# A change to a kernel

A Trainium2 kernel in Tile for eight cores. Each change is traced through the code before it is run; then its result is given, and at the end why.

## The inputs

From the reference program:

~~~python
D_MODEL = 1024
BATCH = 1
SEQ = 128
DEPTH = 1
DEC_BATCH = 1
DEC_SEQ = 512
PAST_LEN = 256
GRID_W = 64
POS_BASE = 10000.0
EPS = 1e-6
HG_HEADS = 4
HG_DK = 128
HG_DV = 128
HG_WIDTH = HG_HEADS * HG_DV
HG_CHUNK = 16
SG_GROUPS = 4
SG_WIDTH = 512
SG_GROUP_DIM = SG_WIDTH // SG_GROUPS
SG_CHUNK = 128
POOL_WINDOWS = (2, 4, 8, 16)
POOL_WIDTH = 512
POOL_GROUP_DIM = POOL_WIDTH // len(POOL_WINDOWS)
N_BRANCH = 3
IN_COLS = 5 * HG_WIDTH + 2 * SG_WIDTH + POOL_WIDTH + N_BRANCH * D_MODEL
D_FF = 2816
CONV_WIDTH = 3
N_MOD = 6
kernel_name = "hybrid_hgrn2_sgmlp_pool_diffusion_step"
_drawn_inputs = setup_float32
def setup_float32(seed: int = 0) -> dict:
    key = jax.random.key(0)
    ks = jax.random.split(key, 32)
    f32 = jnp.float32
    nrm = lambda k, shape, s: jax.random.normal(k, shape, f32) * s
    D = D_MODEL
    return {
        'x_prompt': nrm(ks[0], (BATCH, SEQ, D), 1.0),
        'x_sample': nrm(ks[1], (DEC_BATCH, DEC_SEQ, D), 1.0),
        'c': nrm(ks[2], (DEC_BATCH, D), 1.0),
        'state_hgrn': nrm(ks[3], (DEC_BATCH, DEPTH, 2, HG_HEADS, HG_DK, HG_DV), 0.5),
        'c_ctx': nrm(ks[4], (D,), 1.0),
        'norm_mix': 1.0 + nrm(ks[5], (DEPTH, D), 0.05),
        'norm_ffn': 1.0 + nrm(ks[6], (DEPTH, D), 0.05),
        'w_ada': nrm(ks[7], (DEPTH, D, N_MOD * D), 0.5 * D ** -0.5),
        'b_ada': nrm(ks[8], (DEPTH, N_MOD * D), 0.02),
        'w_in': nrm(ks[9], (DEPTH, D, IN_COLS), D ** -0.5),
        'lb_logits': nrm(ks[10], (DEPTH, 2, HG_WIDTH), 0.5),
        'hg_norm': 1.0 + nrm(ks[11], (DEPTH, HG_DV), 0.05),
        'w_branch_hg': nrm(ks[12], (DEPTH, HG_WIDTH, D), HG_WIDTH ** -0.5),
        'w_branch_sg': nrm(ks[13], (DEPTH, SG_WIDTH, D), SG_WIDTH ** -0.5),
        'w_branch_pool': nrm(ks[14], (DEPTH, POOL_WIDTH, D), POOL_WIDTH ** -0.5),
        'w_out': nrm(ks[15], (DEPTH, D, D), D ** -0.5),
        'sg_norm': 1.0 + nrm(ks[16], (DEPTH, SG_WIDTH), 0.05),
        'sg_w': nrm(ks[17], (DEPTH, SG_GROUPS, SG_CHUNK, SG_CHUNK), SG_CHUNK ** -0.5),
        'sg_b': 1.0 + nrm(ks[18], (DEPTH, SG_GROUPS, SG_CHUNK), 0.1),
        'pool_w': nrm(ks[19], (DEPTH, len(POOL_WINDOWS), POOL_GROUP_DIM, POOL_GROUP_DIM), POOL_GROUP_DIM ** -0.5),
        'pool_scale': 1.0 + nrm(ks[20], (DEPTH, POOL_WIDTH), 0.1),
        'ffn_up': nrm(ks[21], (DEPTH, D, 2 * D_FF), D ** -0.5),
        'ffn_conv_w': nrm(ks[22], (DEPTH, CONV_WIDTH, 2 * D_FF), CONV_WIDTH ** -0.5),
        'ffn_conv_b': nrm(ks[23], (DEPTH, 2 * D_FF), 0.02),
        'ffn_down': nrm(ks[24], (DEPTH, D_FF, D), D_FF ** -0.5),
        'final_norm': 1.0 + nrm(ks[25], (D,), 0.05),
    }
def setup_float32(seed=0):
    import zlib
    import numpy as np
    out = dict(_drawn_inputs(seed))
    spreads = {}
    factors = {'state_hgrn': 25.202,
     'norm_ffn': 4.078,
     'hg_norm': 8.0,
     'sg_norm': 8.0,
     'sg_b': 5.271,
     'pool_scale': 4.014,
     'ffn_conv_b': 8.0}
    for name, (base, spread) in spreads.items():
        noise = np.random.default_rng([zlib.crc32(name.encode()), seed]).standard_normal(out[name].shape)
        drawn = base * np.exp(spread * noise) if base else spread * noise
        out[name] = __import__('jax').numpy.asarray(drawn.astype(out[name].dtype))
    for name, factor in factors.items():
        out[name] = (out[name] * factor).astype(out[name].dtype)
    return out
def setup_inputs():
    return {k: jnp.asarray(v).astype(jnp.bfloat16) for k, v in setup_float32(0).items()}
~~~

## The kernel

This version passes the check below. Parts that the changes do not touch are left out, as marked.

~~~python
import numpy as np
import ml_dtypes
import concourse.bass as bass
from concourse import mybir
F32 = mybir.dt.float32
BF = mybir.dt.bfloat16
U16 = mybir.dt.uint16
I32 = mybir.dt.int32
AF = mybir.ActivationFunctionType
ALU = mybir.AluOpType
G8 = [list(range(8))]
D = 1024
EPS = 1e-6
NLEV = 7
def input_shard_spec():
    return {}
def _consts():
    bf = ml_dtypes.bfloat16
    t = np.arange(128)
    s_, t_ = np.meshgrid(t, t, indexing="ij")
    T = np.zeros((NLEV + 2, 128, 128), np.float32)
    M = np.zeros((6, 128, 32), np.uint16)
    for lv in range(NLEV):
        B = 128 >> lv
        m = (t_ // B) * B + B // 2 - 1
        right = (t_ % B) >= B // 2
        T[lv] = np.where(right, (s_ > m) & (s_ <= t_), (s_ > t_) & (s_ <= m))
    T[NLEV] = s_ <= t_
    T[NLEV + 1] = s_ > t_
    u, v = np.meshgrid(np.arange(32), np.arange(32), indexing="ij")
    for n, B in enumerate((32, 16, 8, 4, 2)):
        M[n] = np.tile((u // B == v // B) & (u % B < B // 2) & (v % B >= B // 2), (4, 1))
    M[5] = np.tile(u == v, (4, 1))
# ... lines 34 to 44 left out
        def full(n):
            a = np.zeros((n, n), np.float32)
            for q in range(n):
                lo, hi = max(q - w // 2, 0), min(q + w // 2, n)
                a[lo:hi, q] = 1.0 / (hi - lo)
                a[q, q] -= 1.0
            return a
# ... lines 52 to 62 left out
def kernel(tc, ins, outs):
# ... lines 64 to 67 left out
    c_id = nc.inline_tensor(np.eye(128).astype(ml_dtypes.bfloat16))
    sp = nc.sync.partition_id()
    vp = nc.vector.partition_id()
    toff = (nc.tensor.partition_id() % 2) * 256
    V, A, P, T = nc.vector, nc.scalar, nc.gpsimd, nc.tensor
    NT, NM = (NLEV + 2) * 128, 6 * 32
    SET6 = "natural_log_exp_and_others"
    def dep(a, b, sync=False):
        tc.add_manual_dep(a.ins, b.ins.name, mybir.DependencyInfo(
            mybir.DependencyClass.Sync if sync else mybir.DependencyClass.NoSync, mybir.DependencyReason.DATA),
            reason="order")
    last = {}
    def load(out, in_, after=None, eng=None):
        eng = eng or nc.sync
        i = eng.dma_start(out=out, in_=in_)
        if id(eng) in last:
            dep(i, last[id(eng)])
        last[id(eng)] = i
        if after is not None:
            dep(i, after, True)
        return i
    import contextlib
    st = contextlib.ExitStack()
    with st:
# ... lines 92 to 98 left out
        xo = p0.tile([80, D], BF, name="xo")
        pos_t = p0.tile([80, D], BF, name="pos_t")
        rowsA = cp.tile([16, 128], BF, name="rowsA")
        idt = cp.tile([128, 128], BF, name="idt")
        load(xo[0:64, :], ins["x_sample"][0].rearrange("(j r i) d -> r j i d", j=4, r=8)[
            bass.ds(sp, 1), :, :, :].rearrange("a j i d -> (a j) i d"))
        load(xo[64:80, :], ins["x_prompt"][0][bass.ds(sp * 16, 16), :])
        load(pos_t[:], c_pos[bass.ds(sp, 1), :, :].rearrange("a p f -> p (a f)"))
        load(rowsA[0:8, :], ins["c_ctx"].rearrange("(a b) -> a b", b=128), eng=nc.scalar)
        load(rowsA[8:16, :], ins["c"][0].rearrange("(a b) -> a b", b=128), eng=nc.scalar)
        load(idt[:], c_id[:, :], eng=nc.scalar)
        pre6 = A.preload_act_table_set(SET6)
        dep(pre6, last[id(nc.scalar)])
        wada_v = ins["w_ada"][0].rearrange("(k p) c -> p k c", p=128)
        wadaA = wp.tile([128, 8, 256], BF, name="wadaA")
        load(wadaA[:], wada_v[:, :, bass.ds(sp * 256, 256)])
        badaA = cp.tile([1, 256], BF, name="badaA")
        load(badaA[:], ins["b_ada"][:, bass.ds(sp * 256, 256)])
        rows = cp.tile([64, 128], BF, name="rows")
        RO = {}
# ... lines 119 to 125 left out
        NR = r0
        win = ins["w_in"][0].rearrange("(k p) c -> p k c", p=128)
        wf = wp.tile([128, 8, 128], BF, name="wf")
        wq = wp.tile([128, 8, 128], BF, name="wq")
        wi = wp.tile([128, 8, 320], BF, name="wi")
        wg = wp.tile([128, 8, 512], BF, name="wg")
        hs = sp // 2
        ds_ = sp % 2
        load(wf[:], win[:, :, bass.ds(hs * 128 + ds_ * 512 + 512, 128)])
        CA = cp.tile([128, NT + NM + 128 + 768], U16, name="CA")
        Tt = CA[:, 0:NT].bitcast(BF).rearrange("p (l f) -> p l f", f=128)
        Mt = CA[:, NT:NT + NM].rearrange("p (l f) -> p l f", f=32)
        causal = CA[:, NT + NM:NT + NM + 128].bitcast(BF)
        bandt = CA[:, NT + NM + 128:].bitcast(BF).rearrange("p (l f) -> p l f", f=128)
        load(wq[:], win[:, :, bass.ds(hs * 128, 128)])
        load(wi[:, :, 0:128], win[:, :, bass.ds(hs * 128 + 1536, 128)])
        ones = cp.tile([128, 128], BF, name="ones")
        V.memset(ones[:], 1.0)
        eps = cp.tile([128, 1], F32, name="eps")
        V.memset(eps[:], EPS)
        def gather(src, dst, pat="R p f -> S p R f"):
            with tc.collective(replica_groups=G8, shared_outs=[dst], sems=1) as cc:
                inc = cc.remote_dma_broadcast_einops(dst, src, remote_sem=cc.sems[0], repeat=pat)
                cc.wait_inc(cc.sems[0], inc, acquire=[dst])
        def a2a(src, dst, pat="R p S f -> S p R f"):
            with tc.collective(replica_groups=G8, shared_outs=[dst], sems=1) as cc:
                inc = cc.remote_dma_broadcast_einops(dst, src, remote_sem=cc.sems[0], rearrange=pat)
                cc.wait_inc(cc.sems[0], inc, acquire=[dst])
        def bc(ap, n):
            return ap.unsqueeze(2).to_broadcast([ap.shape[0], ap.shape[1], n])
        vec = cp.tile([128, 64], F32, name="vec")
        hT_own = None
        xT = wk.tile([128, 8, 80], F32, name="xT")
        hT = wk.tile([128, 8, 640], BF, name="hT", tag="hT")
        cw = cp.tile([128, 6, 4], F32, name="cw")
        wsT = cp.tile([128, 128], BF, name="wsT")
        bcol = cp.tile([128, 1], F32, name="bcol")
        modA = wk.tile([128, 2, 8, 2], F32, name="modA")
        modB = wk.tile([128, 4, 8, 2], F32, name="modB")
        sc = wk.tile([128, 8, 2], BF, name="sc")
        A1 = wk.tile([128, 8, 2], F32, name="A1")
        xf = wk.tile([80, D], BF, name="xf")
        xgr = [p0.tile([128, 8, 328 - 8 * h], BF, name=f"xg{h}") for h in range(2)]
        xgs = [t[:, :, 0:320].rearrange("p r (k t) -> p r k t", k=4) for t in xgr]
        xhTs = [wk.tile([128, 328 - 8 * h], BF, name=f"xhT{h}") for h in range(2)]
        with tc.psum_pool(name="ps0", bufs=1) as ps0:
            pr = ps0.tile([128, 16], BF, name="pr")
            T.transpose(pr[:], rowsA[:], idt[:16, :16])
            vc = wk.tile([128, 16], F32, name="vc")
            ivc = V.tensor_copy(vc[:], pr[:])
            ec = wk.tile([128, 16], F32, name="ec")
# ... lines 177 to 185 left out
            sq = p0.tile([80, D], BF, name="sq")
            ss = wk.tile([80, 1], F32, name="ss")
# ... lines 188 to 191 left out
            xh = p0.tile([80, D], BF, name="xh")
            pm = ps0.tile([128, 2, 2], F32, name="pm")
            for m in range(2):
                for k in range(8):
                    T.matmul(pm[:, m, :], lhsT=wadaA[:, k, m * 128:m * 128 + 128], rhs=sc[:, k, :], start=k == 0, stop=False)
                T.matmul(pm[:, m, :], lhsT=badaA[:, m * 128:m * 128 + 128], rhs=ones[0:1, 0:2], start=False, stop=True)
            pmf = pm[:].rearrange("p m s -> p (m s)")
            V.tensor_copy(xhTs[0][:, 320:324], pmf)
            V.tensor_tensor(xhTs[0][:, 324:328], pmf, xhTs[0][:, 320:324], op=ALU.subtract)
            for h in range(2):
                V.tensor_scalar(xh[:, h * 512:h * 512 + 512], xf[:, h * 512:h * 512 + 512], ss[:], None, op0=ALU.mult)
                px = ps0.tile([128, 4, 80], BF, name=f"px{h}")
                for k in range(4):
                    ipx = T.transpose(px[:, k, :], xh[:, (h * 4 + k) * 128:(h * 4 + k + 1) * 128], idt[:80, :80])
                ixh = V.tensor_copy(xhTs[h][:, 0:320], px[:].rearrange("p k t -> p (k t)"))
                gather(xhTs[h][:], xgr[h][:])
            pv = ps0.tile([128, 64], BF, name="pv")
            i_ = T.transpose(pv[:, :NR], rows[:NR, :], idt[:NR, :NR])
            dep(i_, ipx)
            wt0 = ps0.tile([128, 512], F32, name="wt0")
            for _ in range(7):
                i_ = T.matmul(wt0[:], lhsT=idt[:], rhs=wadaA[:].rearrange("p a c -> p (a c)")[:, bass.ds(toff, 512)], start=True, stop=True)
                dep(i_, ipx)
            prev = i_
            ivec = V.tensor_copy(vec[:, :NR], pv[:, :NR])
# ... lines 217 to 220 left out
            for k in range(8):
# ... lines 222 to 226 left out
                A.activation(hT[:, k, 512:640].rearrange("p (r i) -> p r i", r=8), xg[:, :, k % 4, 64:80],
                             AF.Identity, scale=A1[:, k, 0:1], bias=modA[:, 0, k, 0:1])
            load(CA[:, 0:NT + NM + 128], c_all[bass.ds(sp, 1), :, 0:NT + NM + 128].rearrange("a p f -> p (a f)"), after=mods_i[1])
            for k_, off in enumerate((2560, 3072, 3584)):
                load(wi[:, :, 128 + 64 * k_:192 + 64 * k_], win[:, :, bass.ds(sp * 64 + off, 64)])
            s0 = cp.tile([128, 128], BF, name="s0")
            load(s0[:], ins["state_hgrn"].rearrange("b l e h k v -> (b l e h) k v")[
                bass.ds(ds_ * 4 + hs, 1), :, :].rearrange("a k v -> k (a v)"))
            load(CA[:, NT + NM + 128:], c_all[bass.ds(sp, 1), :, NT + NM + 128:].rearrange("a p f -> p (a f)"))
            load(wg[:, :, 384:512], win[:, :, bass.ds(hs * 128 + 2048, 128)])
            for gi in (2, 0, 1):
                load(wg[:, :, gi * 128:gi * 128 + 128], win[:, :, bass.ds(sp * 128 + 4096 + gi * 1024, 128)])
            wadaB = wp.tile([128, 8, 512], BF, name="wadaB")
            sgw = cp.tile([128, 128], BF, name="sgw")
            load(sgw[:], ins["sg_w"][0][bass.ds(hs, 1), :, :].rearrange("a t s -> t (a s)"))
            rows2 = cp.tile([1, 128], BF, name="rows2")
            load(rows2[:], ins["sg_b"][0][bass.ds(hs, 1), :])
            vgain = cp.tile([128, 64], BF, name="vgain")
            load(vgain[:], ins["sg_norm"][0][bass.ds(sp * 64, 64)].partition_broadcast(128))
            crows = cp.tile([4, 704], BF, name="crows")
            cwv = ins["ffn_conv_w"][0].rearrange("w (a c) -> w a c", a=2)
            load(crows[0:3, :].rearrange("w (a c) -> w a c", a=2), cwv[:, :, bass.ds(sp * 352, 352)])
            load(crows[3:4, :].rearrange("w (a c) -> w a c", a=2),
                 ins["ffn_conv_b"].rearrange("w (a c) -> w a c", a=2)[:, :, bass.ds(sp * 352, 352)])
        sq_st.close()
        s2 = contextlib.ExitStack()
        p2 = s2.enter_context(tc.sbuf_pool(name="p2", bufs=1, reuse_waits="tile"))
        o_snd = wk.tile([128, 8, 80], BF, name="o_snd")
        o_rcv = wk.tile([128, 8, 80], BF, name="o_rcv")
        sg_snd = wk.tile([64, 8, 80], BF, name="sg_snd")
        sg_rcv = wk.tile([64, 8, 80], BF, name="sg_rcv")
        pz_snd = wk.tile([128, 8, 128], BF, name="pz_snd")
        pz_rcv = wk.tile([128, 8, 128], BF, name="pz_rcv")
        P.memset(pz_snd[64:128, :, 48:128], 0.0)
        g_snd = wk.tile([128, 3, 8, 80], BF, name="g_snd")
        thg = wk.tile([128, 3, 8, 80], BF, name="thg")
        hgate = wk.tile([128, 4, 80], F32, name="hgate")
        merged = wk.tile([128, 8, 80], BF, name="merged")
        A2 = wk.tile([128, 8, 2], F32, name="A2")
        wsg = wb.tile([64, 8, D], BF, name="wsg")
        wpl = wb.tile([64, 8, 128], BF, name="wpl")
        wbp = wb.tile([128, 4, D], BF, name="wbp")
        wbh = wb.tile([128, 4, D], BF, name="wbh")
        wo = wb.tile([128, 8, D], BF, name="wo")
        wu = wp.tile([128, 8, 2, 352], BF, name="wu")
        wd = wp.tile([128, 3, D], BF, name="wd")
        with tc.psum_pool(name="psX", bufs=1) as psX, tc.psum_pool(name="psB", bufs=2) as psB:
            zf = psX.tile([128, 5, 128], F32, name="zf", tag="x")
            zqs = psB.tile([128, 512], F32, name="zqs", tag="w")
            zqp = psB.tile([128, 128], F32, name="zqp", tag="w")
            for h in range(2):
# ... lines 278 to 282 left out
                for k in range(h * 4, h * 4 + 4):
                    for j in range(5):
                        i_ = T.matmul(zf[:, j, :], lhsT=hT[:, k, j * 128:j * 128 + 128], rhs=wf[:, k, :],
                                      start=k == 0 and j in (0, 4), stop=k == 7 and j in (3, 4))
                        dep(i_, prev)
                        prev = i_
            eq = p2.tile([128, 640], F32, name="eq")
# ... lines 290 to 292 left out
            e = p2.tile([128, 5, 128], F32, name="e")
# ... lines 294 to 297 left out
            L = p2.tile([128, 5, 128], F32, name="L")
            A.activation(L[:], e[:], AF.Ln, bias=1.0)
            Lb = p2.tile([128, 5, 128], BF, name="Lb")
            iLb = V.tensor_copy(Lb[:], L[:])
            f = p2.tile([128, 5, 128], F32, name="f")
            A.activation(f[:], L[:], AF.Exp, scale=-1.0)
            ktok = p2.tile([128, 5, 128], BF, name="ktok")
            V.tensor_tensor(ktok[:], e[:], f[:], op=ALU.mult)
            A.activation(eq[:], eq[:], AF.Exp, scale=-1.0)
            PM = p2.tile([128, 2, 640], BF, name="PM")
            q1 = vp % 2
            def slot(e_, lo, hi):
                return PM[:, bass.ds(e_, 1), lo:hi].rearrange("p a t -> p (a t)")
            for src, lo, hi in ((zqs, 0, 512), (zqp, 512, 640)):
                V.scalar_tensor_tensor(slot(1 - q1, lo, hi), src[:], float(128 ** -0.5), eq[:, lo:hi], op0=ALU.mult, op1=ALU.mult)
            pk = psB.tile([128, 5, 128], BF, name="pk", tag="w")
            for j in range(5):
                T.transpose(pk[:, j, :], ktok[:, j, :], idt[:])
            V.tensor_copy(slot(q1, 0, 640), pk[:].rearrange("p j t -> p (j t)"))
            Eall = p2.tile([128, NLEV + 1, 640], BF, name="Eall")
            Ev = []
            for l0, l1 in ((0, 4), (4, 8)):
                Dp = psB.tile([128, 4, 128], F32, name="Dp", tag="d")
                for lv in range(l0, l1):
                    if lv < NLEV:
                        T.matmul(Dp[:, lv - l0, :], lhsT=Lb[:, 4, :], rhs=Tt[:, lv, :], start=True, stop=True)
                    else:
                        T.matmul(Dp[:, lv - l0, :], lhsT=Tt[:, NLEV + 1, :], rhs=Lb[:, 4, :], start=True, stop=True)
                A.activation(Eall[:, l0:l1, 512:640], Dp[:], AF.Exp, scale=-1.0)
            Wc = p2.tile([128, 5, 32], BF, name="Wc")
            V.memset(Wc[:], 0.0)
            def blocks(dst, g0, g1):
                for j in range(5):
                    for b in range(4):
                        c0 = j * 128 + b * 32
                        T.matmul(dst[b * 32:b * 32 + 32, j, :], lhsT=g0[:, c0:c0 + 32], rhs=g1[:, c0:c0 + 32], start=True, stop=True)
            X = psX.tile([128, 5, 128], F32, name="X", tag="x")
            for lv in range(NLEV):
                B = 128 >> lv
                Dp = psB.tile([128, 4, 128], F32, name="Dp", tag="d")
                for j in range(4):
                    T.matmul(Dp[:, j, :], lhsT=Lb[:, j, :], rhs=Tt[:, lv, :], start=True, stop=True)
                E = Eall[:, lv, :]
# ... lines 341 to 346 left out
                if lv < 2:
                    for j in range(5):
                        for o in range(0, 128, B):
                            c0 = j * 128 + o
                            T.matmul(X[o:o + B, j, o:o + B], lhsT=Gt[:, c0:c0 + B], rhs=Gt[:, c0:c0 + B], start=True, stop=True)
                else:
                    W = psB.tile([128, 5, 32], F32, name="W", tag="w")
                    blocks(W, Gt, Gt)
                    V.copy_predicated(Wc[:], Mt[:, lv - 2, :].unsqueeze(1).to_broadcast([128, 5, 32]), W[:])
                if lv == 1:
                    Dp = psB.tile([128, 4, 128], F32, name="Dp", tag="d")
                    for j in range(4):
                        T.matmul(Dp[:, j, :], lhsT=Tt[:, NLEV + 1, :], rhs=Lb[:, j, :], start=True, stop=True)
                    kend = p2.tile([128, 5, 128], BF, name="kend")
                    A.activation(Eall[:, NLEV, 0:512], Dp[:].rearrange("p j t -> p (j t)"), AF.Exp, scale=-1.0)
                    V.tensor_tensor(kend[:].rearrange("p j t -> p (j t)"), Eall[:, NLEV, :], ktok[:].rearrange("p j t -> p (j t)"), op=ALU.mult)
                    pdc = psB.tile([128, 5, 2], F32, name="pdc", tag="w")
                    for j in range(5):
                        T.matmul(pdc[:, j, :], lhsT=Lb[:, j, :], rhs=ones[:, 0:2], start=True, stop=True)
                    dec = p2.tile([128, 10], F32, name="dec")
                    A.activation(dec[:], pdc[:].rearrange("p j s -> p (j s)"), AF.Exp, scale=-1.0)
                if lv == 4:
                    Dp = psB.tile([128, 4, 128], F32, name="Dp", tag="d")
                    for j in range(4):
                        T.matmul(Dp[:, j, :], lhsT=Lb[:, j, :], rhs=Tt[:, NLEV, :], start=True, stop=True)
                    qpre = p2.tile([128, 4, 128], BF, name="qpre")
                    A.activation(qpre[:], Dp[:], AF.Exp, scale=-1.0)
                    V.tensor_tensor(qpre[:].rearrange("p j t -> p (j t)"), qpre[:].rearrange("p j t -> p (j t)"), slot(1 - q1, 0, 512), op=ALU.mult)
                if lv == 2:
                    W = psB.tile([128, 5, 32], F32, name="W", tag="w")
                    blocks(W, PM[:, 0, :], PM[:, 1, :])
                    V.copy_predicated(Wc[:], Mt[:, 5, :].unsqueeze(1).to_broadcast([128, 5, 32]), W[:])
                    Ssb = p2.tile([128, 5, 128], BF, name="Ssb")
                    V.tensor_tensor(Ssb[:], X[:], causal.unsqueeze(1).to_broadcast([128, 5, 128]), op=ALU.mult)
            for b in range(4):
                V.tensor_copy(Ssb[b * 32:b * 32 + 32, :, b * 32:b * 32 + 32], Wc[b * 32:b * 32 + 32, :, :])
            load(wpl[:], ins["pool_w"][0].rearrange("g (a c) d -> c (g a) d", c=64), after=Ev[0])
            wov = ins["w_out"][0].rearrange("(r c) d -> c r d", c=128)
            wbpv = ins["w_branch_pool"][0].rearrange("(r c) d -> c r d", c=128)
            wbhv = ins["w_branch_hg"][0].rearrange("(r c) d -> c r d", c=128)
            wsgv = ins["w_branch_sg"][0].rearrange("(r c) d -> c r d", c=64)
            load(wbp[:], wbpv, after=Ev[0])
            load(wbh[:], wbhv, after=Ev[2])
            load(wsg[:, 0:4, :], wsgv[:, 0:4, :], after=Ev[4])
            load(wsg[:, 4:8, :], wsgv[:, 4:8, :], after=Ev[6])
            itok = p2.tile([128, 5, 128], BF, name="itok")
            ztok = p2.tile([128, 5, 192], BF, name="ztok")
            for j0, j1 in ((0, 4), (4, 5)):
                zi = psB.tile([128, 4, 128], F32, name="zi", tag="f")
# ... lines 396 to 399 left out
            for j0, j1 in ((0, 2), (2, 4), (4, 5)):
                zi = psB.tile([128, 2, 192], F32, name="zu", tag="f")
                for j in range(j0, j1):
                    for k in range(8):
                        T.matmul(zi[:, j - j0, :], lhsT=hT[:, k, j * 128:j * 128 + 128], rhs=wi[:, k, 128:320], start=k == 0, stop=k == 7)
                V.tensor_copy(ztok[:, j0:j1, :], zi[:, 0:j1 - j0, :])
            U = psB.tile([128, 4, 128], F32, name="U", tag="d")
            for j in range(4):
                T.matmul(U[:, j, :], lhsT=kend[:, j, :], rhs=itok[:, j, :], start=True, stop=True)
            Up = psB.tile([128, 128], F32, name="Up", tag="w")
            iU = T.matmul(Up[:], lhsT=kend[:, 4, :], rhs=itok[:, 4, :], start=True, stop=True)
            Sall = p2.tile([128, 4, 128], F32, name="Sall")
            tp = [q1 * 3, q1 + 1, 2 - q1, q1 * (-3) + 3]
            def dsl(t, e_):
                return t[:, bass.ds(e_, 1), :].rearrange("p a v -> p (a v)")
            i_ = V.tensor_copy(dsl(Sall, tp[0]), s0[:])
            dep(i_, iLb)
            for n in range(3):
                V.scalar_tensor_tensor(dsl(Sall, tp[n + 1]), dsl(Sall, tp[n]), dec[:, bass.ds(tp[n] * 2, 1)], dsl(U, tp[n]),
                                       op0=ALU.mult, op1=ALU.add)
            Sb = p2.tile([128, 4, 128], BF, name="Sb")
            V.tensor_copy(Sb[:], Sall[:])
            oT = psX.tile([128, 5, 128], F32, name="oT", tag="x")
            for j in range(5):
                T.matmul(oT[:, j, :], lhsT=itok[:, j, :], rhs=Ssb[:, j, :], start=True, stop=j == 4)
                if j < 4:
                    T.matmul(oT[:, j, :], lhsT=Sb[:, j, :], rhs=qpre[:, j, :], start=False, stop=True)
            iosnd = V.tensor_copy(o_snd[:].rearrange("p r (j i) -> p j r i", j=5), oT[:].rearrange("p j (r i) -> p j r i", r=8))
            sfin = wk.tile([128, 128], BF, name="sfin")
            V.tensor_copy(sfin[:], Up[:])
            uv = p2.tile([128, 5, 128], BF, name="uv")
            i0 = A.activation(uv[:], ztok[:, :, 0:128], AF.Gelu_apprx_tanh)
            dep(i0, Ev[-1])
            iuv = i0
            vsq = p2.tile([128, 5, 64], F32, name="vsq")
            V.tensor_tensor(vsq[:], uv[:, :, 64:128], uv[:, :, 64:128], op=ALU.mult)
            vss = p2.tile([128, 5], F32, name="vss")
            ivss = V.tensor_reduce(vss[:], vsq[:], axis=mybir.AxisListType.X, op=ALU.add)
            vssa = p2.tile([128, 8, 5], F32, name="vssa")
            gather(vss[:], vssa[:])
            a2a(o_snd[:], o_rcv[:])
            pws = psB.tile([128, 128], BF, name="pws", tag="w")
            T.transpose(pws[:], sgw[:], idt[:])
            V.tensor_copy(wsT[:], pws[:])
            pb = psB.tile([128, 2], F32, name="pb", tag="w")
            T.matmul(pb[:], lhsT=rows2[:], rhs=ones[0:1, 0:2], start=True, stop=True)
            V.tensor_copy(bcol[:], pb[:, 0:1])
            ppl = psX.tile([64, 5, 128], F32, name="ppl", tag="x")
            for j in range(5):
                terms = [(j, 5)] if j == 4 else [(j, 0 if j == 0 else 2 if j == 3 else 1)]
                if 0 < j < 4:
                    terms.append((j - 1, 3))
                if j < 3:
                    terms.append((j + 1, 4))
                for n_, (sj, bi) in enumerate(terms):
                    T.matmul(ppl[:, j, :], lhsT=ztok[:, sj, 128:192], rhs=bandt[:, bi, :], start=n_ == 0, stop=n_ == len(terms) - 1)
            ippz = V.tensor_copy(pz_snd[0:64, :, 48:128].rearrange("p r (j i) -> p j r i", j=5), ppl[:].rearrange("p j (r i) -> p j r i", r=8))
            px2 = psB.tile([128, 8, 80], BF, name="px2", tag="w")
            for k in range(8):
                i_ = T.transpose(px2[:, k, :], xf[:, k * 128:(k + 1) * 128], idt[:80, :80])
                dep(i_, iU)
            i_ = A.activation(xT[:], px2[:], AF.Copy)
            dep(i_, iuv)
            sp_o = {}
            zg_ = psB.tile([128, 384], F32, name="zg_", tag="f")
            for k in range(8):
                lw = wg[:, k, 384:512]
                T.matmul(zg_[:, 0:256], lhsT=lw, rhs=hT[:, k, bass.ds(toff, 256)], start=k == 0, stop=False)
                T.matmul(zg_[:, 256:384], lhsT=lw, rhs=hT[:, k, 512:640], start=False, stop=k == 7)
            tg = p2.tile([128, 384], F32, name="tg")
            izg = A.activation(tg[:], zg_[:], AF.Tanh, scale=0.5)
            dep(izg, iuv)
            for j in range(3):
                ipz = V.scalar_tensor_tensor(pz_snd[:, :, j * 16:j * 16 + 16], tg[:, j * 128:j * 128 + 128].rearrange("p (r i) -> p r i", r=8), 1.0,
                                             zg_[:, j * 128:j * 128 + 128].rearrange("p (r i) -> p r i", r=8), op0=ALU.add, op1=ALU.mult)
            a2a(pz_snd[:], pz_rcv[:])
            osum = wk.tile([128, 4, 80], F32, name="osum")
            ov = o_rcv[:].rearrange("p (h e) t -> p h e t", e=2)
            iosum = V.tensor_tensor(osum[:], ov[:, :, 0, :], ov[:, :, 1, :], op=ALU.add)
            osq = p2.tile([128, 4, 80], BF, name="osq")
            iosq = V.tensor_tensor(osq[:], osum[:], osum[:], op=ALU.mult)
            def spatial():
                vr = p2.tile([128, 5], F32, name="vr")
                sp_o["vr"] = V.tensor_reduce(vr[:], vssa[:].rearrange("p r j -> p j r"), axis=mybir.AxisListType.X, op=ALU.add)
                va = p2.tile([128, 5], F32, name="va")
                vb = p2.tile([128, 5], F32, name="vb")
                V.tensor_scalar(vr[:], vr[:], 1.0 / 512, EPS, op0=ALU.mult, op1=ALU.add)
                V.tensor_scalar(va[:].bitcast(I32), vr[:].bitcast(I32), 1, None, op0=ALU.arith_shift_right)
                V.tensor_scalar(va[:].bitcast(I32), va[:].bitcast(I32), -1, 0x5F3759DF, op0=ALU.mult, op1=ALU.add)
                for _ in range(2):
                    V.tensor_tensor(vb[:], va[:], va[:], op=ALU.mult)
                    V.scalar_tensor_tensor(vb[:], vb[:], -0.5, vr[:], op0=ALU.mult, op1=ALU.mult)
                    sp_o["nw"] = V.scalar_tensor_tensor(va[:], vb[:], 1.5, va[:], op0=ALU.add, op1=ALU.mult)
                vr = va
                vn = p2.tile([128, 5, 64], BF, name="vn")
                for j in range(5):
                    i_ = V.scalar_tensor_tensor(vn[:, j, :], uv[:, j, 64:128], vr[:, j:j + 1], vgain[:], op0=ALU.mult, op1=ALU.mult)
                    dep(i_, iosq)
                pmx = psB.tile([128, 320], F32, name="pmx", tag="w")
                sp_o["pmx"] = T.matmul(pmx[:], lhsT=wsT[:], rhs=vn[:].rearrange("p j c -> p (j c)"), start=True, stop=True)
                osg = p2.tile([128, 5, 64], BF, name="osg")
                V.scalar_tensor_tensor(osg[:], pmx[:].rearrange("p (j c) -> p j c", j=5), bcol[:], uv[:, :, 0:64], op0=ALU.add, op1=ALU.mult)
                psg = psB.tile([64, 5, 128], BF, name="psg", tag="w")
                for j in range(5):
                    sp_o["psg"] = T.transpose(psg[:, j, :], osg[:, j, :], idt[:])
                sp_o["sg"] = V.tensor_copy(sg_snd[:].rearrange("p r (j i) -> p j r i", j=5), psg[:].rearrange("p j (r i) -> p j r i", r=8))
            spatial()
            pss = psB.tile([128, 320], F32, name="pss", tag="w")
            ipss = T.matmul(pss[:], lhsT=ones[:], rhs=osq[:].rearrange("p h t -> p (h t)"), start=True, stop=True)
            ors = wk.tile([128, 320], F32, name="ors")
            hgh = wk.tile([128, 1], F32, name="hgh")
            V.tensor_scalar(hgh[:], vec[:, RO["hgn"]:RO["hgn"] + 1], 0.5, None, op0=ALU.mult)
            zr = pz_rcv[:].rearrange("p (h e) t -> p h e t", e=2)
            hg_ = hgh[:]
            og = wk.tile([128, 4, 80], F32, name="og")
            for a, b, c_ in ((0, 32, zr[:, :, 0, 0:32]), (32, 64, zr[:, :, 1, 0:32]), (64, 80, zr[:, :, 0, 32:48])):
                V.scalar_tensor_tensor(og[:, :, a:b], c_, hg_, osum[:, :, a:b], op0=ALU.mult, op1=ALU.mult)
            pp1 = psB.tile([128, 4, 80], F32, name="pp1", tag="w")
            for g in range(4):
                for a in range(2):
                    ipp = T.matmul(pp1[:, g, :], lhsT=wpl[:, 2 * g + a, :], rhs=pz_rcv[0:64, 2 * g + a, 48:128], start=a == 0, stop=a == 1)
            pool_o = wk.tile([128, 4, 80], BF, name="pool_o")
            ipool = V.tensor_tensor(pool_o[:], pp1[:], bc(vec[:, RO["psc"]:RO["psc"] + 4], 80), op=ALU.mult)
            gsig = []
            for n_, m in enumerate((2, 0, 1)):
                zs = psB.tile([128, 512], F32, name="zs", tag="d")
                zp = psB.tile([128, 128], F32, name="zp", tag="f")
                for k in range(8):
                    lw = wg[:, k, m * 128:(m + 1) * 128]
                    i_ = T.matmul(zs[:], lhsT=lw, rhs=hT[:, k, 0:512], start=k == 0, stop=k == 7)
                    if n_ == 2 and k == 0:
                        dep(i_, ipss)
                    if n_ == 2 and k == 4:
                        dep(i_, sp_o["pmx"])
                    T.matmul(zp[:], lhsT=lw, rhs=hT[:, k, 512:640], start=k == 0, stop=k == 7)
                gsig.append(A.activation(g_snd[:, m, :, 0:64].rearrange("p r (j i) -> p j r i", j=4),
                                         zs[:].rearrange("p (j r i) -> p j r i", j=4, r=8), AF.Tanh, scale=0.5))
                gsig.append(A.activation(g_snd[:, m, :, 64:80], zp[:].rearrange("p (r i) -> p r i", r=8), AF.Tanh, scale=0.5))
                if n_ == 2:
                    a2a(sg_snd[:], sg_rcv[:])
                a2a(g_snd[:, m], thg[:, m])
            pre6 = A.preload_act_table_set(SET6)
            for i_ in gsig:
                dep(pre6, i_)
            i_ = A.activation(ors[:], pss[:], AF.Ln, scale=1.0 / 128, bias=eps[:])
            dep(i_, pre6)
            iors = A.activation(ors[:], ors[:], AF.Exp, scale=-0.5)
            on = wk.tile([128, 4, 80], BF, name="on")
            ion = V.tensor_tensor(on[:].rearrange("p h t -> p (h t)"), og[:].rearrange("p h t -> p (h t)"), ors[:], op=ALU.mult)
            badaB = cp.tile([1, 512], BF, name="badaB")
            load(badaB[:], ins["b_ada"][:, bass.ds(sp * 512 + 2048, 512)])
            for q in range(2):
                load(wadaB[:, q * 4:q * 4 + 4, :], wada_v[:, q * 4:q * 4 + 4, bass.ds(sp * 512 + 2048, 512)], after=(iuv, iosnd)[q])
            for q in range(4):
                load(wo[:, :, q * 256:q * 256 + 256], wov[:, :, q * 256:q * 256 + 256], after=(sp_o["nw"], gsig[3], sp_o["sg"], ion)[q])
        s2.close()
        s3 = contextlib.ExitStack()
        p3 = s3.enter_context(tc.sbuf_pool(name="p3", bufs=1, reuse_waits="tile"))
        CH = ((0, 48), (48, 80))
        x1c = [wk.tile([128, 8, hi - lo], F32, name=f"x1{n}") for n, (lo, hi) in enumerate(((0, 49), (48, 80)))]
        h2c = [wk.tile([128, 8, hi - lo], BF, name=f"h2o{n}") for n, (lo, hi) in enumerate(((0, 49), (48, 80)))]
        h2g = [wk.tile([128, 8, 8, hi - lo], BF, name=f"h2g{n}") for n, (lo, hi) in enumerate(((0, 49), (48, 80)))]
        with tc.psum_pool(name="psC", bufs=2) as psC:
            macc = p3.tile([128, 2, 320], BF, name="macc")
            pe_b = [None]
            def branch(gi, kt, lhs, rhs):
                pb_ = psC.tile([128, 2, 512], F32, name="pb_", tag="big", bufs=3)
                for b in range(2):
                    for m in range(4):
                        for k in range(kt):
                            M_ = b * 4 + m
                            pe_b[0] = T.matmul(pb_[:, b, m * 80:(m + 1) * 80], lhsT=lhs(k, M_), rhs=rhs(k), start=k == 0, stop=k == kt - 1)
                th = thg[:, gi].rearrange("p (b m) t -> p b (m t)", b=2)
                return pb_[:, :, 0:320], th
            pmB = psC.tile([128, 4, 2], F32, name="pmB", tag="s")
            for m in range(4):
                for k in range(8):
                    T.matmul(pmB[:, m, :], lhsT=wadaB[:, k, m * 128:m * 128 + 128], rhs=sc[:, k, :], start=k == 0, stop=False)
                ipm = T.matmul(pmB[:, m, :], lhsT=badaB[:, m * 128:m * 128 + 128], rhs=ones[0:1, 0:2], start=False, stop=True)
            modB_own = wk.tile([128, 8], F32, name="modB_own")
            V.tensor_copy(modB_own[:], pmB[:].rearrange("p m s -> p (m s)"))
            gather(modB_own[:], modB[:].rearrange("p t (r f) s -> p (t r) (f s)", r=2))
            mt = p3.tile([128, 2, 320], BF, name="mt")
            pbp, th = branch(2, 4, lambda k, m: wbp[:, k, m * 128:(m + 1) * 128], lambda k: pool_o[:, k, :])
            paces = [V.scalar_tensor_tensor(macc[:], th, 1.0, pbp, op0=ALU.add, op1=ALU.mult)]
            pbh, th = branch(0, 4, lambda k, m: wbh[:, k, m * 128:(m + 1) * 128], lambda k: on[:, k, :])
            paces.append(V.scalar_tensor_tensor(mt[:], th, 1.0, pbh, op0=ALU.add, op1=ALU.mult))
            V.tensor_tensor(macc[:], macc[:], mt[:], op=ALU.add)
            pbs, th = branch(1, 8, lambda k, m: wsg[:, k, m * 128:(m + 1) * 128], lambda k: sg_rcv[:, k, :])
            paces.append(V.scalar_tensor_tensor(mt[:], th, 1.0, pbs, op0=ALU.add, op1=ALU.mult))
            imrg = V.tensor_tensor(merged[:].rearrange("p (b m) t -> p b (m t)", b=2), macc[:], mt[:], op=ALU.add)
            wuv = ins["ffn_up"][0].rearrange("(k p) (a c) -> p k a c", p=128, a=2)
            for q in range(2):
                for a in range(2):
                    load(wu[:, q * 4:q * 4 + 4, a, :], wuv[:, q * 4:q * 4 + 4, a, bass.ds(sp * 352, 352)], after=(paces[0], paces[1], paces[1], imrg)[2 * q + a])
            V.tensor_scalar(modB[:, 0], modB[:, 0], 0.5, None, op0=ALU.mult)
            V.scalar_tensor_tensor(A2[:], modB[:, 2], 1.0, bc(vec[:, RO["nffn"]:RO["nffn"] + 8], 2), op0=ALU.add, op1=ALU.mult)
            pc = psC.tile([128, 6, 4], BF, name="pc", tag="s")
            for a in range(2):
                for m in range(3):
                    w = 128 if m < 2 else 96
                    i_ = T.transpose(pc[:w, a * 3 + m, :], crows[:, a * 352 + m * 128:a * 352 + m * 128 + w], idt[:4, :4])
                    dep(i_, pe_b[0])
            for a in range(2):
# ... lines 604 to 606 left out
            po = [psC.tile([128, 4, 80], F32, name=f"po{b}", tag="s") for b in range(2)]
            for M_ in range(8):
                for k in range(8):
                    T.matmul(po[M_ // 4][:, M_ % 4, :], lhsT=wo[:, k, M_ * 128:(M_ + 1) * 128],
                             rhs=merged[:, k, :], start=k == 0, stop=k == 7)
            for n, (lo, hi) in enumerate(((0, 49), (48, 80))):
                x1, h2o, w = x1c[n], h2c[n], hi - lo
                parts = [(lo, min(hi, 64), 1)] + ([(64, hi, 0)] if hi > 64 else [])
                sq_ = p3.tile([128, 8, w], BF, name=f"sqa{n}")
                xn = p3.tile([128, 8, w], F32, name=f"xn{n}")
# ... lines 617 to 627 left out
                p_ = psC.tile([128, w], F32, name=f"pa{n}", tag="big", bufs=3)
                for k in range(8):
                    laststat = T.matmul(p_[:], lhsT=ones[:], rhs=sq_[:, k, :], start=k == 0, stop=k == 7)
                r_ = p3.tile([128, w], F32, name=f"ra{n}")
                i_ = A.activation(r_[:], p_[:], AF.Ln, scale=1.0 / D, bias=eps[:])
# ... lines 633 to 638 left out
        sall = wk.tile([128, 8, 128], BF, name="sall")
# ... lines 640 to 643 left out
        UW = (385, 258)
        h2n = [lt.tile([128, 8, UW[n]], BF, name=f"h2n{n}") for n in range(2)]
# ... lines 646 to 659 left out
        acts = [[lt.tile([128, (384, 257)[n]], BF, name=f"act{n}{m}") for m in range(3)] for n in range(2)]
        y_snd = [lt.tile([128, 8, 8, hi - lo], BF, name=f"ysnd{n}") for n, (lo, hi) in enumerate(CH)]
        y_rcv = [lt.tile([128, 8, 8, hi - lo], BF, name=f"yrcv{n}") for n, (lo, hi) in enumerate(CH)]
        fos = [lt.tile([hi - lo, D], BF, name=f"fo{n}") for n, (lo, hi) in enumerate(CH)]
        falls = [lt.tile([hi - lo, 8, D], BF, name=f"fall{n}") for n, (lo, hi) in enumerate(CH)]
        with tc.psum_pool(name="psD", bufs=2) as psD, tc.psum_pool(name="psE", bufs=1) as psE:
            def up(n):
                for m in range(3):
                    w = 128 if m < 2 else 96
                    cvs = []
                    for a in range(2):
                        U = psD.tile([128, UW[n]], F32, name="U", tag=f"u{a}")
                        for k in range(8):
                            lw = wu[:, k, a, m * 128:m * 128 + w]
                            if n == 0 and m == 0 and a == 0:
                                ga = h2g[0][:, :, k, :]
                                i_ = T.matmul(U[:w, 0:384].rearrange("p (j r i) -> p j r i", j=3, r=8), lhsT=lw,
# ... lines 677 to 682 left out
                        L_ = (384, 257)[n]
                        ci = a * 3 + m
                        cv = lt.tile([128, L_], F32, name=f"cv{a}{n}", bufs=2)
                        cb = lt.tile([128, L_], BF if a else F32, name=f"cb{a}{n}", bufs=2)
# ... lines 687 to 695 left out
                    sl = lt.tile([128, (384, 257)[n]], BF, name=f"sl{n}", bufs=2)
# ... lines 697 to 699 left out
            def down(n, m0, m1):
                for M_ in range(m0, m1):
                    y = psD.tile([128, 384], F32, name="y", tag="y" if n == 0 else ("y", "u0", "u1")[M_ % 3], **({"bufs": 3} if n == 0 or M_ % 3 == 0 else {}))
# ... lines 703 to 721 left out
            def total(n):
                lo, hi = CH[n]
                w = hi - lo
                y2 = psE.tile([128, 8, w], F32, name=f"y2{n}", tag="y2")
                for r in range(8):
                    pe_last[n] = T.matmul(y2[:].rearrange("p m t -> p (m t)"), lhsT=idt[:], rhs=y_rcv[n][:, r].rearrange("p m t -> p (m t)"),
                             start=r == 0, stop=r == 7)
                return y2
            def final(n, y2):
                lo, hi = CH[n]
                w = hi - lo
                x2 = lt.tile([128, 8, w], F32, name=f"x2{n}")
                V.tensor_tensor(x2[:], y2[:], x1c[n][:, :, 0:w], op=ALU.add)
                xb2 = lt.tile([128, 8, w], BF, name=f"xb2{n}")
                V.tensor_tensor(xb2[:], x2[:], bc(vec[:, RO["fin"]:RO["fin"] + 8], w), op=ALU.mult)
                sq_ = lt.tile([128, 8, w], BF, name=f"sqf{n}")
                A.activation(sq_[:], x2[:], AF.Square)
                p_ = psD.tile([w, 1], F32, name=f"pq{n}", tag="y", bufs=3)
                for k in range(8):
                    ipq = T.matmul(p_[:], lhsT=sq_[:, k, :], rhs=ones[:, 0:1], start=k == 0, stop=k == 7)
                pf = psE.tile([w, D], BF, name=f"pf{n}", tag="y2")
# ... lines 743 to 745 left out
                r3 = lt.tile([w, 1], F32, name=f"r3{n}")
# ... lines 747 to 759 left out
            wtile = psE.tile([128, 512], F32, name="wtile", tag="y2")
# ... lines 761 to 780 left out
~~~

## The check

Each version is built for the chip and then run in the instruction-level simulator with its race detector on. The run must end, and the outputs must be finite and agree with the reference within bounds. A version can fail by a data race, a semaphore race, a deadlock, NaN or inf, wrong values, a read of memory that it has not written, or a refusal by the build. The simulator fills memory that was never written with NaN and refuses most reads of bytes that still belong to an earlier tile. Tile gives a tile its slot at its first write; tiles of one tag take their slots in the order in which the code first writes them, while other ready work may be reordered; a deadlock over slots is found when the kernel is built.

## Change 1, to the kernel above

~~~diff
--- before.py
+++ after.py
@@ -68,7 +68,8 @@
     c_id = nc.inline_tensor(np.eye(128).astype(ml_dtypes.bfloat16))
     sp = nc.sync.partition_id()
     vp = nc.vector.partition_id()
-    toff = (nc.tensor.partition_id() % 2) * 256
+    tpid = nc.tensor.partition_id()
+    toff = (tpid % 2) * 256
     V, A, P, T = nc.vector, nc.scalar, nc.gpsimd, nc.tensor
     NT, NM = (NLEV + 2) * 128, 6 * 32
     SET6 = "natural_log_exp_and_others"
@@ -170,6 +171,8 @@
         xhTs = [wk.tile([128, 328 - 8 * h], BF, name=f"xhT{h}") for h in range(2)]
         with tc.psum_pool(name="ps0", bufs=1) as ps0:
             pr = ps0.tile([128, 16], BF, name="pr")
+            wt0 = ps0.tile([128, 512], F32, name="wt0")
+            T.matmul(wt0[:, 0:64], lhsT=ones[:], rhs=ones[:, bass.ds(tpid % 2 * 64, 64)], start=True, stop=True)
             T.transpose(pr[:], rowsA[:], idt[:16, :16])
             vc = wk.tile([128, 16], F32, name="vc")
             ivc = V.tensor_copy(vc[:], pr[:])
@@ -208,9 +211,8 @@
             pv = ps0.tile([128, 64], BF, name="pv")
             i_ = T.transpose(pv[:, :NR], rows[:NR, :], idt[:NR, :NR])
             dep(i_, ipx)
-            wt0 = ps0.tile([128, 512], F32, name="wt0")
             for _ in range(7):
-                i_ = T.matmul(wt0[:], lhsT=idt[:], rhs=wadaA[:].rearrange("p a c -> p (a c)")[:, bass.ds(toff, 512)], start=True, stop=True)
+                i_ = T.matmul(wt0[:], lhsT=idt[:], rhs=wadaA[:, 0:2, :].rearrange("p a c -> p (a c)"), start=True, stop=True)
                 dep(i_, ipx)
             prev = i_
             ivec = V.tensor_copy(vec[:, :NR], pv[:, :NR])
@@ -452,7 +454,7 @@
                 if j < 3:
                     terms.append((j + 1, 4))
                 for n_, (sj, bi) in enumerate(terms):
-                    T.matmul(ppl[:, j, :], lhsT=ztok[:, sj, 128:192], rhs=bandt[:, bi, :], start=n_ == 0, stop=n_ == len(terms) - 1)
+                    ippl = T.matmul(ppl[:, j, :], lhsT=ztok[:, sj, 128:192], rhs=bandt[:, bi, :], start=n_ == 0, stop=n_ == len(terms) - 1)
             ippz = V.tensor_copy(pz_snd[0:64, :, 48:128].rearrange("p r (j i) -> p j r i", j=5), ppl[:].rearrange("p j (r i) -> p j r i", r=8))
             px2 = psB.tile([128, 8, 80], BF, name="px2", tag="w")
             for k in range(8):
@@ -501,7 +503,8 @@
                 V.scalar_tensor_tensor(osg[:], pmx[:].rearrange("p (j c) -> p j c", j=5), bcol[:], uv[:, :, 0:64], op0=ALU.add, op1=ALU.mult)
                 psg = psB.tile([64, 5, 128], BF, name="psg", tag="w")
                 for j in range(5):
-                    sp_o["psg"] = T.transpose(psg[:, j, :], osg[:, j, :], idt[:])
+                    i_ = sp_o["psg"] = T.transpose(psg[:, j, :], osg[:, j, :], idt[:])
+                    sp_o.setdefault("psg0", i_)
                 sp_o["sg"] = V.tensor_copy(sg_snd[:].rearrange("p r (j i) -> p j r i", j=5), psg[:].rearrange("p j (r i) -> p j r i", r=8))
             spatial()
             pss = psB.tile([128, 320], F32, name="pss", tag="w")
@@ -517,19 +520,21 @@
             pp1 = psB.tile([128, 4, 80], F32, name="pp1", tag="w")
             for g in range(4):
                 for a in range(2):
-                    ipp = T.matmul(pp1[:, g, :], lhsT=wpl[:, 2 * g + a, :], rhs=pz_rcv[0:64, 2 * g + a, 48:128], start=a == 0, stop=a == 1)
+                    i_ = ipp = T.matmul(pp1[:, g, :], lhsT=wpl[:, 2 * g + a, :], rhs=pz_rcv[0:64, 2 * g + a, 48:128], start=a == 0, stop=a == 1)
+                    sp_o.setdefault("pp0", i_)
             pool_o = wk.tile([128, 4, 80], BF, name="pool_o")
             ipool = V.tensor_tensor(pool_o[:], pp1[:], bc(vec[:, RO["psc"]:RO["psc"] + 4], 80), op=ALU.mult)
-            gsig = []
+            gsig, g3 = [], {}
             for n_, m in enumerate((2, 0, 1)):
                 zs = psB.tile([128, 512], F32, name="zs", tag="d")
                 zp = psB.tile([128, 128], F32, name="zp", tag="f")
                 for k in range(8):
                     lw = wg[:, k, m * 128:(m + 1) * 128]
                     i_ = T.matmul(zs[:], lhsT=lw, rhs=hT[:, k, 0:512], start=k == 0, stop=k == 7)
-                    if n_ == 2 and k == 0:
+                    g3[k] = i_
+                    if n_ == 2 and k == 2:
                         dep(i_, ipss)
-                    if n_ == 2 and k == 4:
+                    if n_ == 2 and k == 5:
                         dep(i_, sp_o["pmx"])
                     T.matmul(zp[:], lhsT=lw, rhs=hT[:, k, 512:640], start=k == 0, stop=k == 7)
                 gsig.append(A.activation(g_snd[:, m, :, 0:64].rearrange("p r (j i) -> p j r i", j=4),
@@ -538,6 +543,10 @@
                 if n_ == 2:
                     a2a(sg_snd[:], sg_rcv[:])
                 a2a(g_snd[:, m], thg[:, m])
+            dep(ipss, g3[1])
+            dep(sp_o["pmx"], g3[4])
+            dep(sp_o["psg0"], g3[7])
+            dep(sp_o["pp0"], sp_o["psg"])
             pre6 = A.preload_act_table_set(SET6)
             for i_ in gsig:
                 dep(pre6, i_)
@@ -549,9 +558,9 @@
             badaB = cp.tile([1, 512], BF, name="badaB")
             load(badaB[:], ins["b_ada"][:, bass.ds(sp * 512 + 2048, 512)])
             for q in range(2):
-                load(wadaB[:, q * 4:q * 4 + 4, :], wada_v[:, q * 4:q * 4 + 4, bass.ds(sp * 512 + 2048, 512)], after=(iuv, iosnd)[q])
+                load(wadaB[:, q * 4:q * 4 + 4, :], wada_v[:, q * 4:q * 4 + 4, bass.ds(sp * 512 + 2048, 512)], after=(iuv, ippl)[q])
             for q in range(4):
-                load(wo[:, :, q * 256:q * 256 + 256], wov[:, :, q * 256:q * 256 + 256], after=(sp_o["nw"], gsig[3], sp_o["sg"], ion)[q])
+                load(wo[:, :, q * 256:q * 256 + 256], wov[:, :, q * 256:q * 256 + 256], after=(sp_o["pmx"], gsig[5], ion, ion)[q])
         s2.close()
         s3 = contextlib.ExitStack()
         p3 = s3.enter_context(tc.sbuf_pool(name="p3", bufs=1, reuse_waits="tile"))
@@ -591,7 +600,7 @@
             wuv = ins["ffn_up"][0].rearrange("(k p) (a c) -> p k a c", p=128, a=2)
             for q in range(2):
                 for a in range(2):
-                    load(wu[:, q * 4:q * 4 + 4, a, :], wuv[:, q * 4:q * 4 + 4, a, bass.ds(sp * 352, 352)], after=(paces[0], paces[1], paces[1], imrg)[2 * q + a])
+                    load(wu[:, q * 4:q * 4 + 4, a, :], wuv[:, q * 4:q * 4 + 4, a, bass.ds(sp * 352, 352)], after=(paces[1], paces[1], paces[2], paces[2])[2 * q + a])
             V.tensor_scalar(modB[:, 0], modB[:, 0], 0.5, None, op0=ALU.mult)
             V.scalar_tensor_tensor(A2[:], modB[:, 2], 1.0, bc(vec[:, RO["nffn"]:RO["nffn"] + 8], 2), op0=ALU.add, op1=ALU.mult)
             pc = psC.tile([128, 6, 4], BF, name="pc", tag="s")
~~~

### Trace

1. The diff, in order.
 - Head: `tpid` is named and `toff = (tpid % 2) * 256` is built from it.
 - ps0, top: `wt0` is allocated earlier and gets a 64-column matmul from `ones`, with a register-held column offset.
 - ps0, warm-up: the seven matmuls read `wadaA[:, 0:2, :]` instead of a register-held slice.
 - Pool matmuls: the last one is named `ippl`.
 - `spatial`: the first transpose into `psg` is kept as `sp_o["psg0"]`.
 - `pp1`: its first matmul is kept as `sp_o["pp0"]`.
 - Gate loop: `g3[k]` keeps the `zs` matmuls. The waits move from k=0 to k=2 (on `ipss`) and from k=4 to k=5 (on `pmx`).
 - After the loop: four new edges, on `ipss`, `pmx`, `psg0` and `pp0`. The tiles concerned are `pmx`, `psg`, `pss`, `pp1` (psB tag "w", bufs=2) and `zs` (tag "d").
 - Loads: new `after=` targets for `wadaB`, `wo` and `wu`.

2. Early matmul operands. `T.matmul(wt0[:, 0:64], lhsT=ones[:], rhs=ones[:, bass.ds(tpid % 2 * 64, 64)], ...)`: the offset is 0 or 64, so the columns are 0:64 or 64:128 of a [128,128] tile. `ones` is written by `V.memset(ones[:], 1.0)` earlier in the code. lhsT has 128 columns, and the output is 128 partitions by 64 fp32 inside one 2 KiB bank. All operands are legal, and the bytes are written before they are read.

3. Does the moved `wt0` cost a bank? It existed in `ps0` before, under its own name and with bufs=1; [128,512] fp32 fills one bank. Only its first write moves, and the set of tiles in the pool is the same, so the distinct-tag bank total is unchanged. The seven later matmuls overwrite it on the same engine with `start=True`, and no printed line reads it.

4. Warm-up slice. `wadaA` is [128, 8, 256], so `wadaA[:, 0:2, :]` flattened is 2 × 256 = 512 contiguous columns, matching `wt0[:]`. `load(wadaA[:], ...)` writes it. `toff` is still needed by `hT[:, k, bass.ds(toff, 256)]` and is still defined.

5. Direction of an edge. `dep(a, b)` calls `add_manual_dep(a.ins, b.ins.name, ...)`, and `load` uses it as `dep(i, last[id(eng)])`, a new DMA behind an older one. So `dep(a, b)` makes a come after b. The four new edges therefore read as follows.
 - `ipss` after `g3[1]`
 - `pmx` matmul after `g3[4]`
 - `psg0` after `g3[7]`
 - `pp0` after the last `psg` transpose

6. Which matmuls does `g3` hold at that point? For n_=0 (m=2), `g3[0..7]` is filled; n_=1 (m=0) overwrites it; n_=2 (m=1) overwrites it again. After the loop it holds the third gate's eight `zs` matmuls. Inside n_=2, k=2 has `dep(i_, ipss)` and k=5 has `dep(i_, sp_o["pmx"])`.

7. Are the manual edges cyclic by themselves? The eight `zs` matmuls accumulate into one region, `start=k == 0` to `stop=k == 7`, so they keep their order. The chain is g3[0], g3[1], ipss, g3[2], g3[3], g3[4], pmx, g3[5], g3[6], g3[7], psg0, ..., last psg, pp0. Data edges: `ipss` needs `osq`, and `pmx` needs `vn`. `vn` carries `dep(i_, iosq)`, which is upstream as well. `psg0` needs `osg`, which needs `pmx`. Without slots the edges form a line, so no cycle comes from here.

8. Does the slot order of tag "w" agree with that line? The code's first writes of "w" tiles from here on are: `px2`; then, inside the call `spatial()`, `pmx` and `psg`; then, after the call, `pss`; then `pp1`. The line `pss = psB.tile([128, 320], F32, name="pss", tag="w")` stands after `spatial()`, and its only write is `ipss`. So the tag's first-write order is pmx, psg, pss, pp1, and tiles of one tag are first written in that order.

9. Walk the queue of the tag.
 - The "w" slots, two of them, have gone to `pb` and `px2`. Next in turn is `pmx`.
 - `pmx`'s first write waits for `g3[4]`, by `dep(sp_o["pmx"], g3[4])`.
 - `g3[4]` accumulates behind `g3[2]`.
 - `g3[2]` waits for `ipss`, by `if n_ == 2 and k == 2: dep(i_, ipss)`.
 - `ipss` is the first write of `pss`, which may get a slot only after `pmx` and `psg` have had theirs.
 - Hence pmx → g3[4] → g3[2] → ipss → pmx. Nothing in that ring can go first.

10. Does a second ring exist through `psg`? `psg0` waits for `g3[7]`, which sits behind `g3[2]` and so behind `ipss`, while `pss` stands behind `psg` in the tag. That ring is closed as well. The slot count makes it no looser: with two slots, `pss` takes the one that `pmx` gives back after the `osg` read, so it would need `pmx` complete first.

11. Was the earlier version free of this? There `g3[0]` waited for `ipss` and k=4 waited for `pmx`, but no edge put `ipss`, `pmx` or `psg` behind a gate matmul. The order pmx, psg, pss, g3[0], ..., g3[4] satisfied both. The new backward edges create the conflict, and they depend on no value or timing.

12. `pp0` after the last `psg`: `pp1` follows `psg` and `pss` in the tag anyway, so this edge agrees with slot order.

13. The third gate's `zs` (tag "d") takes its slot at `g3[0]`. The n_=0 `zs` before it is freed by its Tanh reads, which wait only for their own matmuls. This tag adds nothing to the ring.

14. Load targets. `ippl` is assigned in the pool loop before `wadaB`'s load. `sp_o["pmx"]`, `gsig[5]` (six entries, indices 0 to 5) and `ion` all exist. For `wu`, `paces` has three entries and `paces[2]` is appended before the loads. Loads on the sync queue are chained in code order. `wo` q=0 waits on `pmx`, which is inside the ring, so these loads only inherit the stall. Without the ring, each target would precede its load without needing it.

15. Weighing. The operands, space and load targets close. The ring in step 9 is certain on every schedule, since it joins a manual edge, an accumulation order and the first-write order of one tag. It is met while slots are being assigned, before any value exists. The forecast is a deadlock over the "w" slots, expected to be found when the kernel is built.

Verdict before the run: it deadlocks (chance of passing: 6 in 100).

### Result

The version deadlocked.

~~~text
concourse.bass_interp.DeadlockException: Deadlock detected!
Core 0, ins I-857, InstMatmult from kernel.py::501 deadlocked waiting for instruction I-945, InstMatmult from kernel.py::533 to start in instruction I-857
Core 0, ins I-859, InstTensorScalarPtr from kernel.py::503 deadlocked waiting for instruction I-857, InstMatmult from kernel.py::501 to complete in instruction I-859
Core 0, ins I-861, InstMatmult from kernel.py::506 deadlocked waiting for instruction I-859, InstTensorScalarPtr from kernel.py::503 to complete in instruction I-861
Core 0, ins I-861, InstMatmult from kernel.py::506 deadlocked waiting for instruction I-857, InstMatmult from kernel.py::501 to start in instruction I-861
Core 0, ins I-861, InstMatmult from kernel.py::506 deadlocked waiting for instruction I-951, InstMatmult from kernel.py::533 to start in instruction I-861
Core 0, ins I-862, InstMatmult from kernel.py::506 deadlocked waiting for instruction I-859, InstTensorScalarPtr from kernel.py::503 to complete in instruction I-862
Core 0, ins I-862, InstMatmult from kernel.py::506 deadlocked waiting for instruction I-861, InstMatmult from kernel.py::506 to start in instruction I-862
Core 0, ins I-862, InstMatmult from kernel.py::506 deadlocked waiting for instruction I-857, InstMatmult from kernel.py::501 to start in instruction I-862
Core 0, ins I-863, InstMatmult from kernel.py::506 deadlocked waiting for instruction I-861, InstMatmult from /
~~~

## Trying a fix

Step 9 found this ring: I-857 at line 501 is the `pmx` matmul, and I-945 at line 533 is `g3[4]`; I-951 is `g3[7]` of step 10. The message is cut before `ipss`. The repair must first write `pss` before `pmx` in tag "w".

~~~diff
--- before.py
+++ after.py
@@ -507,7 +507,7 @@
                     sp_o.setdefault("psg0", i_)
                 sp_o["sg"] = V.tensor_copy(sg_snd[:].rearrange("p r (j i) -> p j r i", j=5), psg[:].rearrange("p j (r i) -> p j r i", r=8))
-            spatial()
             pss = psB.tile([128, 320], F32, name="pss", tag="w")
             ipss = T.matmul(pss[:], lhsT=ones[:], rhs=osq[:].rearrange("p h t -> p (h t)"), start=True, stop=True)
+            spatial()
             ors = wk.tile([128, 320], F32, name="ors")
             hgh = wk.tile([128, 1], F32, name="hgh")
~~~

The tag order becomes `pss`, `pmx`, `psg`, `pp1`, which agrees with the manual edges. The new risk is that `pss` keeps one of two slots until the `Ln` into `ors`, behind `pre6` and all of `gsig`. Those reads need only gate matmuls, which need `ipss` and `pmx` but neither `psg` nor `pp1`, so even a `psg` that waits for the slot of `pss` closes no ring. A later fault hidden by the first remains possible. Chance of passing: 87 in 100.

The patched version passed the check.

The run confirms that the patched order closes no ring; it was not run on a chip. For the check the patch cures the fault and keeps every new edge. It gives up slot freedom: `pss` held a "w" slot until the `Ln` into `ors` before as well, but now `pmx` and `psg` are first written after `pss`, so while it is held they have only the other slot. "The repair must first write `pss` before `pmx` in tag "w"" is too strong: `pss` in `psX` under tag "x", after `ippz` reads `ppl`, would also break the ring.

## Why change 1 failed

The rule that decides the case is the one stated with the check: tiles of one tag are first written in the order in which the code writes them. It adds an order that no data or manual edge shows. Before the change the tag had the same order, but no edge put `pmx` or `psg` behind a gate matmul, so the gates could come after all three.

On a chip. The build stops while the instructions are being ordered, so no program exists and nothing reaches a chip.

The trace in hindsight. The forecast was right. Step 9 decided it, with step 5 supplying the direction of the edges and steps 6 to 8 the matmuls they name, their line and the tag order; step 10 named the second ring. The patched version keeps the new edges and the moved loads, so it bears out step 7, that these edges alone form a line, and it agrees with steps 2 to 4 on the moved `wt0` and the warm-up slice.

To carry over. When a change adds edges that put an earlier tile's first write behind later work, write out the first-write order of that tile's tag and check that no later tile of the tag stands ahead of that work.
